# A change to a kernel

A Trainium2 kernel in raw Bass. Each change is traced through the code before it is run; then its result is given, and at the end why.

## The inputs

From the reference program:

~~~python
D_MODEL = 2048
BATCH = 1
SEQ = 256
DEPTH = 1
BRANCH_W = D_MODEL // 2
N_BRANCHES = 3
CONV_A_WIDTH = 31
ATT_PATTERNS = ((128, 1), (512, 4), (2048, 16))
ATT_GROUPS = len(ATT_PATTERNS)
ATT_HEADS = 8
ATT_HEAD_DIM = BRANCH_W // ATT_HEADS
ATT_W = ATT_GROUPS * ATT_HEADS * ATT_HEAD_DIM
ATT_BLOCK = 128
CONV_C_WIDTH = 3
OFF_Q = 2 * BRANCH_W
OFF_K = OFF_Q + ATT_W
OFF_V = OFF_K + ATT_W
OFF_C = OFF_V + ATT_W
OFF_G = OFF_C + 3 * BRANCH_W
N_IN = OFF_G + N_BRANCHES * D_MODEL
MOE_EXPERTS = 64
MOE_TOPK = 8
MOE_GROUPS = 8
MOE_TOPK_GROUPS = 4
MOE_FFN = D_MODEL // 8
MOE_SHARED_FFN = MOE_FFN
MOE_ROUTED_SCALE = 2.5
MOE_BLOCK = 128
LN_EPS = 1e-5
NEG_INF = -1e30
kernel_name = "hybrid_gated_conformer_dilated_shortconv_moe"
_drawn_inputs = setup_inputs
def setup_inputs(seed: int = 0) -> dict:
    key = jax.random.key(seed)
    ks = jax.random.split(key, 21)
    L, D, F = DEPTH, D_MODEL, MOE_FFN
    beta = (8.0 * DEPTH) ** -0.25
    def nrm(k, shape, scale):
        return jax.random.normal(k, shape, jnp.float32) * scale
    return {
        "x": nrm(ks[0], (BATCH, SEQ, D), 1.0),
        "w_in": nrm(ks[1], (L, D, N_IN), D ** -0.5),
        "conv_a_w": nrm(ks[2], (L, CONV_A_WIDTH, BRANCH_W), CONV_A_WIDTH ** -0.5),
        "conv_a_b": nrm(ks[3], (L, BRANCH_W), 0.01),
        "ln_a_g": 1.0 + nrm(ks[4], (L, BRANCH_W), 0.01),
        "ln_a_b": nrm(ks[5], (L, BRANCH_W), 0.01),
        "conv_c_w": nrm(ks[6], (L, CONV_C_WIDTH, BRANCH_W), CONV_C_WIDTH ** -0.5),
        "w_branch": nrm(ks[7], (L, N_BRANCHES, BRANCH_W, D), BRANCH_W ** -0.5),
        "w_out": nrm(ks[8], (L, D, D), D ** -0.5 * beta),
        "ln1_g": 1.0 + nrm(ks[9], (L, D), 0.01),
        "ln1_b": nrm(ks[10], (L, D), 0.01),
        "router_w": nrm(ks[11], (L, D, MOE_EXPERTS), D ** -0.5),
        "router_bias": nrm(ks[12], (L, MOE_EXPERTS), 0.01),
        "w_gate": nrm(ks[13], (L, MOE_EXPERTS, D, F), D ** -0.5),
        "w_up": nrm(ks[14], (L, MOE_EXPERTS, D, F), D ** -0.5),
        "w_down": nrm(ks[15], (L, MOE_EXPERTS, F, D), F ** -0.5 * beta),
        "ws_gate": nrm(ks[16], (L, D, MOE_SHARED_FFN), D ** -0.5),
        "ws_up": nrm(ks[17], (L, D, MOE_SHARED_FFN), D ** -0.5),
        "ws_down": nrm(ks[18], (L, MOE_SHARED_FFN, D), MOE_SHARED_FFN ** -0.5 * beta),
        "ln2_g": 1.0 + nrm(ks[19], (L, D), 0.01),
        "ln2_b": nrm(ks[20], (L, D), 0.01),
    }
def setup_inputs(seed=0):
    import zlib
    import numpy as np
    out = dict(_drawn_inputs(seed))
    spreads = {}
    factors = {'conv_a_b': 3.419, 'ln_a_g': 4.488, 'ln_a_b': 10.77, 'ln2_g': 33.893, 'ln2_b': 33.377}
    for name, (base, spread) in spreads.items():
        noise = np.random.default_rng([zlib.crc32(name.encode()), seed]).standard_normal(out[name].shape)
        drawn = base * np.exp(spread * noise) if base else spread * noise
        out[name] = __import__('jax').numpy.asarray(drawn.astype(out[name].dtype))
    for name, factor in factors.items():
        out[name] = (out[name] * factor).astype(out[name].dtype)
    return out
~~~

## The kernel

This version passes the check below. Parts that the changes do not touch are left out, as marked.

~~~python
from contextlib import ExitStack
import concourse.bass as bass
from concourse import mybir
P = 128
F32 = mybir.dt.float32
F32R = mybir.dt.float32r
I32 = mybir.dt.int32
U32 = mybir.dt.uint32
ACT = mybir.ActivationFunctionType
ALU = mybir.AluOpType
AX_X = mybir.AxisListType.X
KB = 1024
N_GROUPS_ATT = 3
# ... lines 14 to 25 left out
class Unit:
    def __init__(self, base, length, i, j):
        self.n = base + length * i + j
        self.ring = j % 4
        self.bank = j % 2
        self.half = j % 2
        self.raw = (j // 2) % 2
        self.raw_count = base // 4 + (length // 4) * i + j // 4 + 1
        self.bank_count = base // 2 + (length // 2) * i + j // 2
        self.first = isinstance(i, int) and base + length * i + j < 4
        self.first_bank = isinstance(i, int) and base + length * i + j < 2
class ExpertUnit:
    def __init__(self, first, q, c, j):
        self.n = 24 * q + c
        self.ring = c % 4
        self.loads = 6 * q + (c - first) // 4 + 1
        self.j = j
def build(nc, x, w_in, conv_a_w, conv_a_b, ln_a_g, ln_a_b, conv_c_w, w_branch, w_out, ln1_g, ln1_b,
# ... lines 44 to 46 left out
    TOK = x.shape[1]
# ... lines 48 to 50 left out
    CT = C // P
    TAPS_A = conv_a_w.shape[1]
    TAPS_C = conv_c_w.shape[1]
    HEADS = CT
    ATT_W = N_GROUPS_ATT * C
# ... lines 56 to 58 left out
    E = w_gate.shape[1]
# ... lines 60 to 68 left out
    HALF = HEADS // 2
# ... lines 70 to 72 left out
    with ctx:
        base0 = -(-nc.sbuf_base // 32) * 32
        def at(name, shape, dt, kb):
            return nc.alloc_sbuf_tensor_at(name, shape, dt, offset=base0 + int(kb * KB))
# ... lines 77 to 87 left out
        q_k = at("q_k", [P, 2 * N_GROUPS_ATT, HALF, TOK], F32, 128)
        q_t, k_t = q_k[:, 0:N_GROUPS_ATT, :, :], q_k[:, N_GROUPS_ATT:, :, :]
        v_rows = at("v_rows", [P, N_GROUPS_ATT, HALF, TT, P], F32, 152)
        merged = at("merged", [P, KT, TOK], F32, 128)
        branch_hi = at("branch_hi", [P, CT, TOK], F32R, 144)
        branch_lo = at("branch_lo", [P, CT, TOK], F32R, 152)
        a_mean = at("a_mean", [P, TOK], F32, 160)
        a_rstd = at("a_rstd", [P, TOK], F32, 161)
        branch = at("branch", [P, 3, CT, TOK], F32, 164)
        att_p = [at(f"att_p{r}", [P, N_GROUPS_ATT * 2 * P], F32, 180 + 3 * r) for r in range(2)]
# ... lines 98 to 104 stand in the diff
        gates = at("gates", [P, CT, TOK], F32, 197)
        zeros = at("zeros", [P, 512], F32, 186)
        par = at("par", [P, CT, N_PAR], F32, 205)
        ident = at("ident", [P, P], F32, 206.25)
        ones = at("ones", [P, P], F32, 206.75)
        tiny = at("tiny", [P, 64], F32, 207.25)
        jobs = at("jobs", [P, 1], I32, 207.59375)
        neg_max = [tiny[:, r:r + 1] for r in range(2)]
# ... lines 113 to 157 left out
        masked = at("masked", [P, TT, E], F32, 197.5)
# ... lines 159 to 171 left out
        stats = at("stats", [P, TT, 4, 6], F32, 204.625)
        before = at("before", [P, P], F32, 205)
        my_row = at("my_row", [P, TT, TOPK], F32, 206)
        my_idx = at("my_idx", [P, TT, TOPK], U32, 206.0625)
        my_w = at("my_w", [P, TT, TOPK], F32, 206.125)
        ps_proj = [nc.alloc_psum_tensor(f"ps_proj{r}", [P, 512], F32) for r in range(2)]
        ps_s = [nc.alloc_psum_tensor(f"ps_s{r}", [P, 1024], F32) for r in range(2)]
# ... lines 179 to 184 stand in the diff
        out2 = out[0]
        w_in_v = w_in[0].rearrange("(t p) c -> p t c", p=P)
        w_branch_v = w_branch[0].rearrange("n (t p) c -> p (n t) c", p=P)
        w_out_v = w_out[0].rearrange("(t p) c -> p t c", p=P)
        gate_v = w_gate[0].rearrange("e (p t) f -> e p (t f)", p=P)
        up_v = w_up[0].rearrange("e (p t) f -> e p (t f)", p=P)
        down_v = w_down[0].rearrange("e (t p) c -> e p t c", p=P)
# ... lines 192 to 194 left out
        s_x, s_par, s_const, s_residue, s_turned, s_xhi, s_xlo = map(sem, (
            "s_x", "s_par", "s_const", "s_residue", "s_turned", "s_xhi", "s_xlo"))
# ... lines 197 to 199 left out
        s_scored, s_masked, s_exp, s_norm, s_pturn, s_pt, s_av, s_att = map(sem, (
            "s_scored", "s_masked", "s_exp", "s_norm", "s_pturn", "s_pt", "s_av", "s_att"))
# ... lines 202 to 210 left out
        s_w = [sem(f"s_w{r}") for r in range(4)]
        s_select, s_gathered, s_xthi, s_xtlo, s_sig, s_hidden, s_hturned, s_hthi, s_htlo, s_y, s_yw = map(sem, (
            "s_select", "s_gathered", "s_xthi", "s_xtlo", "s_sig", "s_hidden", "s_hturned", "s_hthi", "s_htlo",
            "s_y", "s_yw"))
        s_mine, s_ln2p, s_done, s_used, s_turned_par, s_par_t, s_jobs = map(sem, (
            "s_mine", "s_ln2p", "s_done", "s_used", "s_turned_par", "s_par_t", "s_jobs"))
        s_jobsel, s_turning = map(sem, ("s_jobsel", "s_turning"))
# ... lines 218 to 224 stand in the diff
                                ("cb", CT // 4, 4), ("gb", 6, 12), ("out", KT // 4, 4)):
            segs.append(seg(name, n, length, units))
            units += n * length
        at_seg = {s["name"]: s for s in segs}
        BASE_OUT = at_seg["out"]["base"]
        def chunk(name, i, c):
            if name in ("qk0", "v0", "qk1", "v1"):
                first = {"qk": 0, "v0": 6, "v1": 6}[name if name in ("v0", "v1") else "qk"]
                col = OFF_Q + first * C + i * C + int(name[-1]) * (C // 2) + c * 256
            elif name == "aval":
                col = i * 512 + c * 256
            elif name == "agate":
                col = C + i * 512 + c * 256
            elif name in ("cb", "cc", "ch"):
                col = OFF_C + ("cb", "cc", "ch").index(name) * C + i * 512 + c * 256
# ... lines 240 to 248 left out
        def raw_half(u, w):
            if w:
                return raw[u.raw][:, :].rearrange("p (t c) -> p t c", t=CT)[:, :, u.half * 256:u.half * 256 + 256]
            return raw[u.raw][:, :].rearrange("p (t c) -> p t c", t=KT)[:, :, u.half * P:u.half * P + P]
# ... lines 253 to 256 left out
        def pair_out(j):
            if j // 2 == 0:
                return ps_s[0][:, 512 * (j % 2):512 * (j % 2) + 2 * P]
            return ps_proj[j % 2][:, 0:2 * P]
        def stream(eng, per_unit, evacuate, after=lambda name, i, j: None):
            prev = None
            for s in segs:
                def body(i, s=s, prev=prev):
                    for j in range(s["len"]):
                        u = Unit(s["base"], s["len"], i, j)
                        per_unit(s["name"], i, j, u)
                        if j >= 3:
                            evacuate(s["name"], i, j - 3, Unit(s["base"], s["len"], i, j - 3))
                        elif not (isinstance(i, int) and i == 0):
                            jj = s["len"] + j - 3
                            evacuate(s["name"], i - 1, jj, Unit(s["base"], s["len"], i - 1, jj))
                        elif prev is not None:
                            jj = prev["len"] + j - 3
# ... lines 275 to 286 stand in the diff
        JOB = LAST_DOWN + 2
        assert units % 4 == 0
        def expert_unit(q, k, j):
            if isinstance(q, int) and q == 0 and k == 0:
                return ExpertUnit(units, 0, FIRST + j, j)
            return ExpertUnit(units, q, FIRST - 2 + 6 * k + j, j)
        def experts_stream(eng, per_unit, event):
# ... lines 294 to 296 left out
            def body(q, before):
                todo = before + [(q, k, j) for k, j in steps(q)]
                for at_unit in range(len(before), len(todo)):
                    qq, k, j = todo[at_unit]
                    per_unit(qq, k, expert_unit(qq, k, j))
                    if at_unit >= 3:
                        qq, k, j = todo[at_unit - 3]
                        event(qq, k, expert_unit(qq, k, j))
            tail = steps(1)[-3:]
            body(0, [])
            with eng.Fori(1, QUADS - 1) as q:
                body(q, [(q - 1, k, j) for k, j in tail])
            body(QUADS - 1, [(QUADS - 2, k, j) for k, j in tail])
# ... lines 310 to 312 left out
        def evacuated(eng, name):
            for r in range(2):
                eng.wait_ge(s_ev[r], at_seg[name]["base"] // 2)
        def layer_norm_rows(eng, g, b, n):
# ... lines 317 to 319 left out
            eng.wait_ge(s_dve, dve_done(8))
            for tt in range(TT):
                nc.vector.bn_aggr(mean_var[:, tt, :], stats[:, tt, :, :]).then_inc(s_dve, 1)
            eng.wait_ge(s_dve, dve_done(2))
            nc.vector.tensor_scalar(var_eps, mean_var[:, :, 1], LN_EPS, None, ALU.add).then_inc(s_var, 1)
            eng.wait_ge(s_std, n + 1)
            nc.vector.reciprocal(rstd, std).then_inc(s_dve, 1)
            eng.wait_ge(s_dve, dve_done(1))
            for tt in range(TT):
                nc.vector.tensor_scalar(acc[:, tt, :], acc[:, tt, :], mean_var[:, tt, 0:1], rstd[:, tt:tt + 1],
                                        ALU.subtract, ALU.mult).then_inc(s_dve, 1)
                eng.wait_ge(s_dve, dve_done(1))
                if tt == 0:
                    eng.wait_ge(s_ln2p if n else s_lnp, 32)
# ... lines 334 to 343 left out
        def _(sp):
            for s in segs:
                def body(i, s=s):
                    for c in range(s["len"] // 2):
                        u = Unit(s["base"], s["len"], i, 2 * c)
                        if not u.first:
                            sp.wait_ge(s_lo, u.n - 2)
                        if s["name"] == "gb" and c >= 4:
                            dst = raw[u.raw][:, :].rearrange("p (t c) -> p t c", t=CT)
                        else:
                            dst = raw[u.raw][:, :].rearrange("p (t c) -> p t c", t=KT)
                        sp.dma_start(dst, chunk(s["name"], i, c)).then_inc(s_raw[u.raw], 16)
                body(0)
                with sp.Fori(1, s["n"]) as i:
                    body(i)
# ... lines 359 to 374 left out
            with sp.Fori(0, MAX_JOBS // 4) as i:
# ... lines 376 to 387 left out
        def _(pool):
            pool.memset(ident[:, :], 0.0).then_inc(s_pool, 1)
            pool.memset(ones[:, :], 1.0).then_inc(s_const, 1)
            pool.wait_ge(s_pool, pool_done(1))
            pool.affine_select(out=ident[:, :], in_=ident[:, :], compare_op=ALU.not_equal, fill=1.0, base=0,
                               pattern=[[-1, P]], channel_multiplier=1).then_inc(s_const, 1)
            pool.iota(dist[:, :], pattern=[[-1, 2 * P]], base=P, channel_multiplier=1).then_inc(s_const, 1)
            pool.memset(a_pad[:, :, 0:TAPS_A - 1], 0.0).then_inc(s_const, 1)
            pool.wait_ge(s_residue, 3)
            for g in range(N_GROUPS_ATT):
                m = mask[:, g, :, :].rearrange("p a b -> p (a b)")
                pool.affine_select(out=m, in_=m, compare_op=ALU.is_ge, fill=MASKED, base=P,
# ... lines 400 to 402 left out
            pool.affine_select(out=m, in_=m, compare_op=ALU.is_ge, fill=MASKED, base=0,
                               pattern=[[1, 2 * P]], channel_multiplier=-1).then_inc(s_const, 1)
# ... lines 405 to 407 left out
                pool.wait_ge(s_mm, 2 * n + 1)
                row = E * SLOTS + n * P
                pool.dma_start(y_dram[row:row + P, :].rearrange("p (b c) -> p b c", c=512),
                               zeros[:, :].unsqueeze(1).to_broadcast([P, D // 512, 512])).then_inc(s_cleared, 16)
            for j in range(CT):
                pool.wait_ge(s_asig, j + 1)
                row = a_pad[:, j, TAPS_A - 1:]
# ... lines 415 to 421 stand in the diff
                w = 4 * i + k
                pool.wait_ge(s_gated, w + 1)
                if not (isinstance(w, int) and w == 0):
                    pool.wait_ge(s_added, w)
                m = merged[:, bass.ds((i % 2) * CT + 2 * k, 2), :]
                pool.tensor_tensor(m, m, gated[k % 2][:, :, :], ALU.add).then_inc(s_added, 1)
            for k in range(4):
                add_branch(0, k)
            with pool.Fori(1, 6) as i:
# ... lines 431 to 438 left out
            pool.iota(iota_slot[:, :], pattern=[[1, TOK]], base=0, channel_multiplier=0,
                      allow_small_or_imprecise_dtypes=True).then_inc(s_tab, 1)
            pool.iota(row_base[:, :], pattern=[[SLOTS, E]], base=1, channel_multiplier=0,
                      allow_small_or_imprecise_dtypes=True).then_inc(s_tab, 1)
            pool.iota(tok_no, pattern=[[P, TT]], base=0, channel_multiplier=1,
# ... lines 444 to 446 left out
            pool.affine_select(out=before[:, :], in_=before[:, :], compare_op=ALU.is_ge, fill=0.0, base=-1,
# ... lines 448 to 456 left out
            with pool.Fori(0, E) as e:
# ... lines 458 to 462 left out
            with pool.Fori(0, MAX_JOBS) as i:
# ... lines 464 to 480 left out
        def _(act):
# ... lines 482 to 486 left out
            for n in range(8):
                act.wait_ge(s_turned, n + 1)
                tt, t = n // 4, n % 4 * 4
                nc.scalar.activation(x_hi[:, t:t + 4, tt * P:(tt + 1) * P],
                                     turn_ring[n % 2].rearrange("p (t c) -> p t c", t=4), ACT.Copy).then_inc(s_xhi, 1)
            def split(name, i, j, u):
                if u.half == 0:
                    act.wait_ge(s_raw[u.raw], 16 * u.raw_count)
                if not u.first:
                    act.wait_ge(s_mm, u.n - 3)
                w = wide(name, j)
                nc.scalar.activation(tiles(w_hi, u, w), raw_half(u, w), ACT.Copy).then_inc(s_hi, 1)
            def evacuate(name, i, j, u):
                if name in ("ch", "cb", "out") or wide(name, j):
# ... lines 501 to 503 left out
                if name in ("qk0", "qk1"):
                    both = q_k[:, bass.ds(i, 1), j, :]
                    ins = nc.scalar.activation(both.rearrange("p a c -> p (a c)"), ps, ACT.Copy)
                elif name in ("v0", "v1"):
                    m = j // 2 * 2
                    dst = v_rows[:, bass.ds(i, 1), m:m + 2, j % 2, :].rearrange("p a h c -> p (a h) c")
                    ins = nc.scalar.activation(dst, pair_out(j).rearrange("p (h c) -> p h c", h=2), ACT.Copy)
                elif name == "aval":
                    dst = a_pad[:, bass.ds(4 * i + j, 1), TAPS_A - 1:].rearrange("p a c -> p (a c)")
                    if j == 0 and isinstance(i, int):
                        act.wait_ge(s_const, 4)
                    ins = nc.scalar.activation(dst, ps, ACT.Copy)
                elif name == "agate":
# ... lines 517 to 524 left out
                elif name == "cc":
                    if j == 0 and isinstance(i, int):
                        act.wait_ge(s_const, 6)
                    dst = c_pad[:, bass.ds(4 * i + j, 1), TAPS_C - 1:].rearrange("p a c -> p (a c)")
                    ins = nc.scalar.activation(dst, ps, ACT.Copy)
                else:
                    if j == 0 and not (isinstance(i, int) and i == 0):
                        act.wait_ge(s_gated, 4 * i)
                    elif j == 0:
# ... lines 534 to 568 stand in the diff
                if first and last and name == "cb":
                    act.wait_ge(s_avar, 1)
                    nc.scalar.activation(a_rstd[:, :], a_mean[:, :], ACT.Sqrt).then_inc(s_astd, 1)
                    act.wait_ge(s_anorm, 1)
                    for c in range(CT):
                        nc.scalar.activation(branch[:, 0, c, :], branch[:, 0, c, :], ACT.Silu,
                                             scale=par[:, c, TAPS_A + 1:TAPS_A + 2],
                                             bias=par[:, c, TAPS_A + 2:TAPS_A + 3]).then_inc(s_aout, 1)
                if name == "gb" and j == 6:
                    if first:
                        act.wait_ge(s_aout, CT)
                        evacuated(act, "gb")
                    nc.scalar.activation(branch_hi[:, :, :],
                                         branch[:, bass.ds(i // 2, 1), :, :].rearrange("p n t c -> p (n t) c"),
                                         ACT.Copy).then_inc(s_brhi, 1)
                if name == "out" and first and j == 2:
                    act.wait_ge(s_added, 24)
                    for c in range(4):
                        nc.scalar.activation(merged_hi[:, 4 * c:4 * c + 4, :], merged[:, 4 * c:4 * c + 4, :],
                                             ACT.Copy).then_inc(s_mhi, 1)
            stream(act, split, evacuate, after)
            def expert_split(u):
                act.wait_ge(s_w[u.ring], 16 * u.loads)
                act.wait_ge(s_mm, u.n - 3)
                nc.scalar.activation(w_hi[:, u.ring, :], exp_raw[u.ring][:, :], ACT.Copy).then_inc(s_hi, 1)
            def take_gathered(g):
                for t in range(KT // 2):
                    act.wait_ge(s_gathered, KT * g + 2 * t + 1)
                    nc.scalar.activation(xt_hi[:, 2 * t:2 * t + 2, :].rearrange("p a c -> p (a c)"),
                                         gathered[2 * t % 3], ACT.Copy).then_inc(s_xthi, 1)
# ... lines 599 to 609 left out
            for tt in range(TT):
                act.wait_ge(s_ln, tt + 1)
                nc.scalar.activation(h_hi[:, tt, :].rearrange("p (t q) -> p t q", t=KT),
                                     acc[:, tt, :].rearrange("p (q t) -> p t q", t=KT), ACT.Copy).then_inc(s_hhi, 1)
# ... lines 614 to 616 left out
            nc.scalar.activation(scores[:, :, :], ps_s[1][:, 0:TT * E].rearrange("p (a e) -> p a e", a=TT),
# ... lines 618 to 623 left out
            nc.scalar.activation(sh_ht_hi[:, :, :], turn_ring[0].rearrange("p (f c) -> p f c", f=FT),
                                 ACT.Copy).then_inc(s_shthi, 1)
            def take_hidden(e, r):
                act.wait_ge(s_hturned, e + 2)
                nc.scalar.activation(ht_hi[r][:, :, :], turn_ring[0][:, 0:FT * SLOTS].rearrange("p (f c) -> p f c", f=FT),
                                     ACT.Copy).then_inc(s_hthi, 1)
            def take_rows(e, n):
# ... lines 631 to 633 left out
                for half in range(2):
                    nc.scalar.activation(y_rows[:, half * 1024:(half + 1) * 1024], down_out[half][0:SLOTS, :],
                                         ACT.Copy).then_inc(s_y, 1)
# ... lines 637 to 654 left out
            with act.Fori(0, MAX_JOBS // 4) as i:
# ... lines 656 to 669 left out
        def _(dve):
            dve.wait_ge(s_const, 4)
# ... lines 672 to 679 left out
            for r in range(2):
                dve.wait_ge(s_turned_par, r + 1)
                nc.vector.tensor_copy(par[:, 4 * r:4 * r + 4, :],
                                      ps_s[1][:, r * 512:r * 512 + 4 * N_PAR].rearrange("p (a b) -> p a b", b=N_PAR)
# ... lines 684 to 695 left out
                                        ALU.subtract).then_inc(s_lo, 1)
            def evacuate(name, i, j, u):
                if not (name in ("ch", "cb", "out") or wide(name, j)):
                    return
                dve.wait_ge(s_mm, u.n + 1)
                if name == "ch":
                    n = 4 * i + j
# ... lines 703 to 708 stand in the diff
                    dve.wait_ge(s_ev[u.bank], u.bank_count + 1)
                    y = branch[:, 2, bass.ds(n, 1), :].rearrange("p a c -> p (a c)")
                    for k in range(TAPS_C):
                        v = c_pad[:, bass.ds(n, 1), k:k + TOK].rearrange("p a c -> p (a c)")
                        w = par[:, bass.ds(n, 1), TAPS_A + 3 + k:TAPS_A + 4 + k].rearrange("p a c -> p (a c)")
                        if k == 0:
                            ins = nc.vector.tensor_scalar(y, v, w, None, ALU.mult)
# ... lines 716 to 719 left out
                elif name == "cb":
                    y = branch[:, 2, bass.ds(4 * i + j, 1), :].rearrange("p a c -> p (a c)")
# ... lines 722 to 728 left out
                else:
                    k = j - 8
                    w = 4 * i + k
                    if not (isinstance(w, int) and w < 2):
                        dve.wait_ge(s_added, w - 1)
                    if k == 0:
                        dve.wait_ge(s_ev[0], u.bank_count)
                        dve.wait_ge(s_ev[1], u.bank_count)
                    nc.vector.tensor_tensor(gated[k % 2][:, :, :].rearrange("p a c -> p (a c)"), ps_proj[u.bank][:, :],
                                            gates[:, 2 * k:2 * k + 2, :].rearrange("p a c -> p (a c)"),
# ... lines 739 to 747 stand in the diff
                    p = att_p[r][:, 0:3 * kt * P].rearrange("p (g k) -> p g k", g=N_GROUPS_ATT)
                    m = mask[:, :, 2 - kt:2, :].rearrange("p g a b -> p g (a b)")
                    nc.vector.tensor_tensor_reduce(p, ps_s[r][:, 0:3 * kt * P].rearrange("p (g k) -> p g k", g=N_GROUPS_ATT),
# ... lines 751 to 763 stand in the diff
                    nc.vector.tensor_scalar(att_p[r][:, 0:3 * kt * P], att_p[r][:, 0:3 * kt * P], row_rcp[r], None,
                                            ALU.mult).then_inc(s_norm, 1)
            def conv_tap(tap, const):
                if const and tap == 0:
                    dve.wait_ge(s_glu, CT)
                    dve.wait_ge(s_par_t, 2)
                else:
                    dve.wait_ge(s_conv, CT * tap)
                for c in range(CT):
                    v = a_pad[:, c, bass.ds(tap, TOK)]
                    w = par[:, c, bass.ds(tap, 1)]
                    y = branch[:, 0, c, :]
                    if const and tap == 0:
                        ins = nc.vector.tensor_scalar(y, v, w, par[:, c, TAPS_A:TAPS_A + 1], ALU.mult, ALU.add)
                    else:
                        ins = nc.vector.scalar_tensor_tensor(out=y, in0=v, scalar=w, in1=y, op0=ALU.mult, op1=ALU.add)
# ... lines 780 to 795 stand in the diff
                    dve.wait_ge(s_dve, dve_done(1))
                    nc.vector.tensor_tensor(branch[:, 0, :, :], branch[:, 0, :, :],
                                            a_mean[:, :].unsqueeze(1).to_broadcast([P, CT, TOK]),
                                            ALU.subtract).then_inc(s_acent, 1)
                if first and j == 3 and name == "cb":
                    dve.wait_ge(s_asum, 2)
                    nc.vector.tensor_scalar(a_mean[:, :], ps_s[0][:, 512:512 + TOK], 1.0 / C, LN_EPS, ALU.mult,
# ... lines 803 to 806 left out
                    nc.vector.tensor_tensor(branch[:, 0, :, :], branch[:, 0, :, :],
                                            a_mean[:, :].unsqueeze(1).to_broadcast([P, CT, TOK]),
                                            ALU.mult).then_inc(s_anorm, 1)
                if name == "gb" and j == 6:
                    dve.wait_ge(s_brhi, i + 1)
                    nc.vector.tensor_tensor(branch_lo[:, :, :],
                                            branch[:, bass.ds(i // 2, 1), :, :].rearrange("p n t c -> p (n t) c"),
                                            branch_hi[:, :, :].bitcast(F32), ALU.subtract).then_inc(s_brlo, 1)
                if name == "out" and first and j == 2:
# ... lines 816 to 881 left out
            step(nc.vector.tensor_tensor(by_group(masked), by_group(choice), spread(group_in), ALU.mult))
            step(nc.vector.tensor_tensor(by_group(masked), by_group(masked), spread(group_out), ALU.add))
            batch(nc.vector.max(best[:, tt, :], masked[:, tt, :]) for tt in range(TT))
            batch(nc.vector.match_replace(left[:, tt, :], best[:, tt, :], masked[:, tt, :], CHOSEN) for tt in range(TT))
# ... lines 886 to 889 left out
            step(nc.vector.tensor_tensor(slot_of[:, :, :], slot_of[:, :, :],
                                         ps_s[1][:, 512:512 + TT * E].rearrange("p (a e) -> p a e", a=TT), ALU.add))
            nc.vector.tensor_copy(count_of[:, :], ps_s[1][:, 512 + TT * E:512 + (TT + 1) * E]).then_inc(s_counted, 1)
# ... lines 893 to 909 left out
            for tt in range(TT):
                dve.wait_ge(s_shd, tt + 1)
                for half in range(2):
                    cols = acc[:, tt, half * 1024:(half + 1) * 1024]
                    nc.vector.scalar_tensor_tensor(out=cols, in0=cols, scalar=ALPHA, in1=down_out[half][:, :],
                                                   op0=ALU.mult, op1=ALU.add).then_inc(s_shacc, 1)
            def outputs_of_tokens():
# ... lines 917 to 943 left out
                step(nc.vector.tensor_scalar(masked[:, :, :], slot_of[:, :, :], float(SLOTS), None, ALU.is_ge))
                step(nc.vector.tensor_tensor(masked[:, :, :], masked[:, :, :],
# ... lines 946 to 948 left out
                step(nc.vector.tensor_tensor(row_of[:, :, :], row_of[:, :, :], masked[:, :, :], ALU.add))
# ... lines 950 to 961 left out
            def event(q, k, u):
                e = 4 * q + k
                first = isinstance(q, int) and q == 0
# ... lines 965 to 974 left out
                if u.j == 4 and k == 2 and first:
# ... lines 976 to 979 left out
            with dve.Fori(0, MAX_JOBS // 4) as i:
                with dve.If(n_jobs > 4 * i):
                    for k in range(4):
                        e = dve.value_load(job_expert[0:1, bass.ds(4 * i + k, 1)], min_val=0, max_val=E - 1)
                        first = dve.value_load(job_first[0:1, bass.ds(4 * i + k, 1)], min_val=0,
                                               max_val=(BLOCKS - 1) * SLOTS)
                        for tt in range(TT):
                            ins = nc.vector.tensor_scalar(select[:, tt, k * SLOTS:(k + 1) * SLOTS],
                                                          iota_slot[:, bass.ds(first, SLOTS)],
# ... lines 989 to 1010 left out
        def _(pe):
            pe.wait_ge(s_const, 2)
            pe.wait_ge(s_par, 16 * 5)
            for r in range(2):
                for c in range(4):
                    ins = pe.transpose(ps_s[1][:, r * 512 + c * N_PAR:r * 512 + (c + 1) * N_PAR],
                                       par_rows[:, (4 * r + c) * P:(4 * r + c + 1) * P], ident[0:N_PAR, 0:N_PAR])
                ins.then_inc(s_turned_par, 1)
            def turn_tokens(rows, first, seen, seen_base):
                for n in range(8):
# ... lines 1021 to 1023 left out
                    for k in range(4):
                        ins = pe.transpose(turn_ring[n % 2][:, k * P:(k + 1) * P],
                                           rows[:, tt, (t + k) * P:(t + k + 1) * P], ident[:, :])
# ... lines 1027 to 1030 left out
            def multiply(name, i, j, u):
                if by_pair(name) and j % 2 == 0:
                    return
                pe.wait_ge(s_lo, u.n + 1)
                if by_pair(name):
                    for r in range(2):
                        pe.wait_ge(s_ev[r], u.bank_count - 1)
                elif not u.first_bank:
                    pe.wait_ge(s_ev[u.bank], u.bank_count)
                w = wide(name, j)
                hi, lo = tiles(w_hi, u, w), tiles(w_lo, u, w)
                ps = ps_proj[u.bank]
                if w:
                    if j == 8:
                        pe.wait_ge(s_brlo, i + 1)
                    for half in range(2):
                        n = 0
                        for t in range(CT):
                            for a, b in ((hi, branch_hi), (hi, branch_lo), (lo, branch_hi)):
                                ins = pe.matmul(ps[:, half * TOK:(half + 1) * TOK], a[:, t, half * P:(half + 1) * P],
                                                b[:, t, :], start=(n == 0), stop=(n == 3 * CT - 1))
                                n += 1
                elif by_pair(name):
                    hi, lo = (a[:, u.ring - 1:u.ring + 1, :].rearrange("p r (t c) -> p r t c", t=KT) for a in (w_hi, w_lo))
                    m_hi, m_lo = (merged_hi, merged_lo) if name == "out" else (x_hi, x_lo)
                    if name == "out" and j == 1 and isinstance(i, int):
                        pe.wait_ge(s_mlo, 4)
                    for tt in range(TT):
                        n = 0
                        for t in range(KT):
                            for a, b in ((m_hi, hi), (m_hi, lo), (m_lo, hi)):
                                ins = pe.matmul(pair_out(j - 1 + tt), a[:, t, tt * P:(tt + 1) * P], b[:, :, t, :],
                                                start=(n == 0), stop=(n == 3 * KT - 1))
                                n += 1
                    ins.then_inc(s_mm, 2)
                    return
                else:
                    n = 0
                    for t in range(KT):
                        for a, b in ((hi, x_hi), (hi, x_lo), (lo, x_hi)):
# ... lines 1071 to 1127 stand in the diff
                    for r, h in enumerate((h_hi, h_lo)):
                        m = 2 * t + r
                        if m >= 3:
                            pe.wait_ge(s_xtlo if (m - 3) % 2 else s_xthi, KT // 2 * g + (m - 3) // 2 + 1)
                        for a in range(2):
                            for tt in range(TT):
                                c = (2 * t + a) * P
# ... lines 1135 to 1159 left out
            for tt in range(TT):
                for t in range(KT):
                    for x in (xt_hi, xt_lo):
                        ins = pe.matmul(ps_s[1][:, tt * E:(tt + 1) * E], x[:, t, tt * P:(tt + 1) * P].bitcast(F32),
# ... lines 1164 to 1169 left out
            count = lambda k: ps_s[1][:, 512 + k * E:512 + (k + 1) * E]
# ... lines 1171 to 1176 left out
            for f in range(FT):
                for tt in range(TT):
                    ins = pe.transpose(turn_ring[0][:, f * TOK + tt * P:f * TOK + (tt + 1) * P],
                                       hidden[tt][:, f * P:(f + 1) * P], ident[:, :])
# ... lines 1181 to 1198 left out
            def turn_hidden(e, r):
# ... lines 1200 to 1203 left out
                for f in range(FT):
                    ins = pe.transpose(turn_ring[0][:, f * SLOTS:(f + 1) * SLOTS], hidden[r][0:SLOTS, f * P:(f + 1) * P],
                                       ident[0:SLOTS, 0:SLOTS])
# ... lines 1207 to 1243 left out
            with pe.Fori(0, MAX_JOBS // 4) as i:
# ... lines 1245 to 1282 left out
~~~

## The check

Each version is built for the chip and then run in the instruction-level simulator with its race detector on. The run must end, and the outputs must be finite and agree with the reference within bounds. A version can fail by a data race, a semaphore race, a deadlock, NaN or inf, wrong values, a read of memory that it has not written, or a refusal by the build. The simulator fills memory that was never written with NaN and refuses most reads of bytes that still belong to an earlier tile.

## Change 1, to the kernel above

~~~diff
--- before.py
+++ after.py
@@ -98,7 +98,7 @@
         a_pad = at("a_pad", [P, CT, TAPS_A - 1 + TOK], F32, 188)
         c_pad = at("c_pad", [P, CT, TAPS_C - 1 + TOK], F32, 188)
         gated = [at(f"gated{r}", [P, 2, TOK], F32, 188 + 2 * r) for r in range(2)]
-        p_t = at("p_t", [P, 2 * N_GROUPS_ATT, P], F32, 197)
+        p_t = [at("p_t0", [P, N_GROUPS_ATT, P], F32, 203), at("p_t1", [P, 2 * N_GROUPS_ATT, P], F32, 197)]
         mask = at("mask", [P, N_GROUPS_ATT, 2, P], F32, 200)
         a_sig = [at(f"a_sig{r}", [P, TOK], F32, 203 + r) for r in range(2)]
         a_sq = at("a_sq", [P, CT, TOK], F32, 197)
@@ -179,6 +179,8 @@
         ps_t = nc.alloc_psum_tensor("ps_t", [P, 1024], F32)
         turn_ring = [ps_s[0][:, 0:512], ps_s[0][:, 512:1024]]
         down_out = [ps_s[1], ps_t]
+        turned_p = [ps_s[0][:, 512:1024], ps_t[:, 0:768]]
+        attended = [ps_t[:, 768:768 + P], ps_t[:, 768 + P:768 + 2 * P]]
         gathered = [ps_s[0][:, 0:512], ps_s[0][:, 512:1024], ps_proj[0][:, :]]
         y_dram = nc.dram_tensor("y_dram", ((E + MAX_JOBS) * SLOTS, D), F32, kind="Internal").ap()
         x2 = x[0]
@@ -218,7 +220,7 @@
         s_got = [sem(f"s_got{r}") for r in range(N_GATHER)]
         s_pool, s_dve, s_zeros, s_cleared = map(sem, ("s_pool", "s_dve", "s_zeros", "s_cleared"))
         def seg(name, n, length, base):
-            return {"name": name, "n": n, "len": length, "base": base}
+            return {"name": name, "n": n, "len": length, "base": base, "unroll": name in ("aval", "cc")}
         segs, units = [], 0
         for name, n, length in (("qk0", 6, 4), ("v0", 3, 4), ("aval", CT // 4, 4), ("agate", CT // 4, 4),
                                 ("qk1", 6, 4), ("v1", 3, 4), ("cc", CT // 4, 4), ("ch", CT // 4, 4),
@@ -275,12 +277,15 @@
                             evacuate(prev["name"], prev["n"] - 1, jj, Unit(prev["base"], prev["len"], prev["n"] - 1, jj))
                         after(s["name"], i, j)
                 body(0)
-                with eng.Fori(1, s["n"]) as i:
-                    body(i)
+                if s["unroll"]:
+                    for i in range(1, s["n"]):
+                        body(i)
+                else:
+                    with eng.Fori(1, s["n"]) as i:
+                        body(i)
                 prev = s
             for j in range(prev["len"] - 3, prev["len"]):
                 evacuate(prev["name"], prev["n"] - 1, j, Unit(prev["base"], prev["len"], prev["n"] - 1, j))
-        JOBS = 2 * HALF
         SHARED = units
         FIRST = SHARED + 6
         LAST_DOWN = FIRST + 4 + 6 * (E - 1)
@@ -415,7 +420,7 @@
                 pool.tensor_tensor(row, row, a_sig[j % 2][:, :], ALU.mult).then_inc(s_glu, 1)
             pool.wait_ge(s_conv, CT * TAPS_A)
             pool.memset(c_pad[:, :, 0:TAPS_C - 1], 0.0).then_inc(s_const, 1)
-            pool.wait_ge(s_att, 2 * JOBS)
+            pool.wait_ge(s_att, 4 * HALF)
             pool.memset(merged[:, :, :], 0.0).then_inc(s_pool, 1)
             pool.wait_ge(s_pool, pool_done(1))
             def add_branch(i, k):
@@ -534,35 +539,41 @@
                         act.wait_ge(s_aout, CT)
                     ins = nc.scalar.activation(gates[:, j, :], ps, ACT.Sigmoid)
                 ins.then_inc(s_ev[u.bank], 1)
-            def attention(half):
-                def exps(job):
-                    r, w = job % 2, N_GROUPS_ATT * P * (job % 2 + 1)
-                    n = JOBS * half + job
+            def exps(half, head):
+                for r in range(2):
+                    n = 2 * (HALF * half + head) + r
+                    w = N_GROUPS_ATT * P * (r + 1)
                     act.wait_ge(s_masked, n + 1)
                     nc.scalar.activation(att_p[r][:, 0:w], att_p[r][:, 0:w], ACT.Exp, bias=neg_max[r],
                                          accum_out=row_sum[r]).then_inc(s_exp, 1)
-                exps(0)
-                for job in range(JOBS):
-                    n = JOBS * half + job
-                    kt = job % 2 + 1
-                    if job + 1 < JOBS:
-                        exps(job + 1)
+            def take_probs(half, head):
+                for r in range(2):
+                    n = 2 * (HALF * half + head) + r
                     act.wait_ge(s_pturn, n + 1)
-                    if n >= 1:
-                        act.wait_ge(s_av, n)
-                    nc.scalar.activation(p_t[:, 0:3 * kt, :],
-                                         ps_t[:, 0:3 * kt * P].rearrange("p (a b) -> p a b", b=P),
+                    if HALF * half + head:
+                        act.wait_ge(s_av, HALF * half + head)
+                    nc.scalar.activation(p_t[r][:, :, :],
+                                         turned_p[r][:, 0:3 * (r + 1) * P].rearrange("p (a b) -> p a b", b=P),
                                          ACT.Copy).then_inc(s_pt, 1)
-                    act.wait_ge(s_av, n + 1)
-                    nc.scalar.activation(branch[:, 1, HALF * half + job // 2, (job % 2) * P:(job % 2 + 1) * P],
-                                         ps_t[:, 768:768 + P], ACT.Copy).then_inc(s_att, 1)
+            def take_values(half, head):
+                act.wait_ge(s_av, HALF * half + head + 1)
+                for r in range(2):
+                    nc.scalar.activation(branch[:, 1, HALF * half + head, r * P:(r + 1) * P], attended[r],
+                                         ACT.Copy).then_inc(s_att, 1)
+            def attend(half, w):
+                if 5 <= w < 5 + HALF:
+                    exps(half, w - 5)
+                if 6 <= w < 6 + HALF:
+                    take_probs(half, w - 6)
+                if 7 <= w < 7 + HALF:
+                    take_values(half, w - 7)
             def after(name, i, j):
                 first = isinstance(i, int) and i == 0
                 last = j == 3
-                if first and last and name == "aval":
-                    attention(0)
-                if first and last and name == "cc":
-                    attention(1)
+                if name in ("aval", "cc"):
+                    attend(int(name == "cc"), 4 * i + j)
+                if name in ("agate", "ch") and first:
+                    attend(int(name == "ch"), 8 + j)
                 if first and last and name == "ch":
                     act.wait_ge(s_acent, 1)
                     nc.scalar.activation(a_sq[:, :, :], branch[:, 0, :, :], ACT.Square).then_inc(s_asq, 1)
@@ -703,6 +714,7 @@
                     if j == 0 and isinstance(i, int):
                         evacuated(dve, "ch")
                         dve.wait_ge(s_const, 6)
+                        dve.wait_ge(s_pturn, 4 * HALF)
                         dve.wait_ge(s_cleared, 16 * (MAX_JOBS // 2))
                     dst = c_pad[:, bass.ds(n, 1), TAPS_C - 1:].rearrange("p a c -> p (a c)")
                     nc.vector.tensor_tensor(dst, ps_proj[u.bank][:, 0:TOK], dst, ALU.mult).then_inc(s_ev[u.bank], 1)
@@ -739,9 +751,11 @@
                                             ALU.mult).then_inc(s_gated, 1)
                     dve.wait_ge(s_gated, w + 1)
                     dve.sem_inc(s_ev[u.bank], 1)
-            def attention(half):
-                def masked(job):
-                    n, r, kt = JOBS * half + job, job % 2, job % 2 + 1
+            def softmax(half, head):
+                for r in range(2):
+                    n, kt = 2 * (HALF * half + head) + r, r + 1
+                    if n == 0:
+                        dve.wait_ge(s_const, 5)
                     dve.wait_ge(s_scored, n + 1)
                     if n >= 2:
                         dve.wait_ge(s_pturn, n - 1)
@@ -751,13 +765,8 @@
                                                    m, SCALE, NEG, ALU.add, ALU.max, row_max[r]).then_inc(s_dve, 1)
                     dve.wait_ge(s_dve, dve_done(1))
                     nc.vector.tensor_scalar(neg_max[r], row_max[r], -1.0, None, ALU.mult).then_inc(s_masked, 1)
-                if half == 0:
-                    dve.wait_ge(s_const, 5)
-                masked(0)
-                for job in range(JOBS):
-                    n, r, kt = JOBS * half + job, job % 2, job % 2 + 1
-                    if job + 1 < JOBS:
-                        masked(job + 1)
+                for r in range(2):
+                    n, kt = 2 * (HALF * half + head) + r, r + 1
                     dve.wait_ge(s_exp, n + 1)
                     nc.vector.reciprocal(row_rcp[r], row_sum[r]).then_inc(s_dve, 1)
                     dve.wait_ge(s_dve, dve_done(1))
@@ -780,16 +789,16 @@
                     ins.then_inc(s_conv, 1)
             def after(name, i, j):
                 first = isinstance(i, int) and i == 0
-                if first and j == 3 and name == "aval":
-                    attention(0)
+                if name in ("aval", "cc") and 5 <= 4 * i + j:
+                    softmax(int(name == "cc"), 4 * i + j - 5)
+                if name in ("agate", "ch") and first and j == 0:
+                    softmax(int(name == "ch"), HALF - 1)
                 if name == "qk1" and (j == 3 or not first):
                     conv_tap(4 * i + j - 3, first)
                 if name == "v1" and first:
                     conv_tap(21 + j, False)
                 if name == "v1" and not first and j < 3:
                     conv_tap(25 + 3 * (i - 1) + j, False)
-                if first and j == 3 and name == "cc":
-                    attention(1)
                 if first and j == 3 and name == "ch":
                     dve.wait_ge(s_asum, 1)
                     nc.vector.tensor_scalar(a_mean[:, :], ps_s[0][:, 0:TOK], 1.0 / C, None, ALU.mult).then_inc(s_dve, 1)
@@ -1071,57 +1080,68 @@
                             ins = pe.matmul(ps[:, 0:TOK], a[:, t, :], b[:, t, :], start=(n == 0), stop=(n == 3 * KT - 1))
                             n += 1
                 ins.then_inc(s_mm, 1)
-            def attention(half):
-                def score(job):
-                    n, r, kt, head = JOBS * half + job, job % 2, job % 2 + 1, job // 2
+            def scores_of(half, head):
+                for kt in (1, 2):
+                    n = 2 * (HALF * half + head) + kt - 1
                     if n >= 2:
                         pe.wait_ge(s_masked, n - 1)
                     for g in range(N_GROUPS_ATT):
-                        ins = pe.matmul(ps_s[r][:, g * kt * P:(g + 1) * kt * P],
+                        ins = pe.matmul(ps_s[kt - 1][:, g * kt * P:(g + 1) * kt * P],
                                         q_t[:, g, head, (kt - 1) * P:kt * P], k_t[:, g, head, 0:kt * P],
                                         start=True, stop=True)
                     ins.then_inc(s_scored, 1)
-                evacuated(pe, "aval" if half == 0 else "cc")
-                score(0)
-                for job in range(JOBS):
-                    n, r, kt, head = JOBS * half + job, job % 2, job % 2 + 1, job // 2
-                    if job + 1 < JOBS:
-                        score(job + 1)
+            def turn_probs(half, head):
+                for kt in (1, 2):
+                    n = 2 * (HALF * half + head) + kt - 1
                     pe.wait_ge(s_norm, n + 1)
-                    if n >= 1:
-                        pe.wait_ge(s_pt, n)
-                        pe.wait_ge(s_att, n)
+                    if n >= 2:
+                        pe.wait_ge(s_pt, n - 1)
+                        pe.wait_ge(s_att, 2 * (HALF * half + head))
                     for m in range(3 * kt):
-                        ins = pe.transpose(ps_t[:, m * P:(m + 1) * P], att_p[r][:, m * P:(m + 1) * P], ident[:, :])
+                        ins = pe.transpose(turned_p[kt - 1][:, m * P:(m + 1) * P], att_p[kt - 1][:, m * P:(m + 1) * P],
+                                           ident[:, :])
                     ins.then_inc(s_pturn, 1)
+            def values(half, head):
+                for kt in (1, 2):
+                    n = 2 * (HALF * half + head) + kt - 1
                     pe.wait_ge(s_pt, n + 1)
                     for m in range(3 * kt):
-                        ins = pe.matmul(ps_t[:, 768:768 + P], v_rows[:, m // kt, head, m % kt, :], p_t[:, m, :],
+                        ins = pe.matmul(attended[kt - 1], v_rows[:, m // kt, head, m % kt, :], p_t[kt - 1][:, m, :],
                                         start=(m == 0), stop=(m == 3 * kt - 1))
-                    ins.then_inc(s_av, 1)
+                ins.then_inc(s_av, 1)
             def channel_sum(src, col):
                 for c in range(CT):
                     ins = pe.matmul(ps_s[0][:, col:col + TOK], ones[:, :], src[:, c, :], start=(c == 0), stop=(c == CT - 1))
                 ins.then_inc(s_asum, 1)
-            def between(name):
-                if name == "aval":
-                    attention(0)
-                if name == "cc":
-                    attention(1)
-                if name == "ch":
+            def before_unit(name, w):
+                if name in ("aval", "cc"):
+                    half = int(name == "cc")
+                    if 3 <= w < 3 + HALF:
+                        if w == 3:
+                            evacuated(pe, name)
+                        scores_of(half, w - 3)
+                    if 4 <= w < 4 + HALF:
+                        turn_probs(half, w - 4)
+                if name == "ch" and w == 0:
                     pe.wait_ge(s_conv, CT * TAPS_A)
                     channel_sum(branch[:, 0, :, :], 0)
-                if name == "cb":
+                if name == "cb" and w == 0:
                     pe.wait_ge(s_asq, 1)
                     channel_sum(a_sq, 512)
+            def after_unit(name, w):
+                if name in ("aval", "cc") and 4 <= w < 4 + HALF:
+                    values(int(name == "cc"), w - 4)
             for s in segs:
-                for j in range(s["len"]):
-                    if j == 3:
-                        between(s["name"])
-                    multiply(s["name"], 0, j, Unit(s["base"], s["len"], 0, j))
-                with pe.Fori(1, s["n"]) as i:
+                name = s["name"]
+                for i in range(s["n"] if s["unroll"] else 1):
                     for j in range(s["len"]):
-                        multiply(s["name"], i, j, Unit(s["base"], s["len"], i, j))
+                        before_unit(name, 4 * i + j)
+                        multiply(name, i, j, Unit(s["base"], s["len"], i, j))
+                        after_unit(name, 4 * i + j)
+                if not s["unroll"]:
+                    with pe.Fori(1, s["n"]) as i:
+                        for j in range(s["len"]):
+                            multiply(name, i, j, Unit(s["base"], s["len"], i, j))
             def gather_tokens(g, ready, count):
                 pe.wait_ge(ready, count)
                 for t in range(KT // 2):
~~~

### Trace

1. The hunks in order.
 - `p_t` becomes two buffers, `p_t0` at KB 203 (1.5 KB) and `p_t1` at KB 197 (3 KB).
 - `turned_p` and `attended` are new views of `ps_s[0]` and `ps_t`.
 - `seg` gains `unroll` for aval and cc, and `stream` unrolls those two.
 - `JOBS` is removed, and pool's wait becomes `4 * HALF`.
 - ACT's attention is split into `exps`, `take_probs` and `take_values`, staged by `attend(half, w)`.
 - DVE adds `dve.wait_ge(s_pturn, 4 * HALF)` in ch. Its softmax is per head and called from `after`.
 - PE has `scores_of`, `turn_probs` and `values`, called around `multiply`. `s_av` now counts heads, not jobs.

2. Sizes. C is 1024, so CT = 8, HEADS = 8 and HALF = 4. aval has n = 2 trips of 4, so w = 0..7, and the tail in agate takes w = 8..11. With `s_pt` at two per head and `s_att` at two per head, pool's `4 * HALF` = 16 matches 8 heads by 2. The old value was 2·JOBS = 16, so the count agrees.

3. Does `p_t0` (203 to 204.5) collide with `a_sig` (203 to 205)? The agate evacuation of unit 0 comes at j = 3, while `take_values(0, 3)` comes at w = 10, agate j = 2. It waits `act.wait_ge(s_av, HALF * half + head + 1)` = 4 on the same queue. PE's last read of `p_t0` for that half comes before that increment, so the first `a_sig` write is behind it. `p_t1` (197 to 200) ends where `mask` begins.

4. Operands. Transposes and matmuls write PSUM from SBUF operands, and ACT reads PSUM; all are legal. `turned_p[0]` is the second bank of `ps_s[0]`, apart from the scores in columns 0:384. A score matmul with kt = 2 writes 256 columns at 0, 256 and 512, each within one bank. Each transpose is 128 columns wide, aligned within its bank.

5. PE for head 0, half 0. Before w = 3 comes `scores_of(0, 0)`, `s_scored` = 2. Before w = 4 comes `scores_of(0, 1)`, then `turn_probs(0, 0)`. The scores of head 1 need `s_masked` 1 and 2, and the transposes need `s_norm` 1 and 2. Both come from DVE's `softmax(0, 0)` at 4i + j = 5. Can DVE and ACT reach stage 5 while PE has finished only units 0..3? ACT's split at stage 5 needs `act.wait_ge(s_mm, u.n - 3)`, unit 1 done, and its evacuation of unit 2 needs unit 2 done. Both are met, so `exps(0, 0)` runs and `s_pturn` reaches 2 with no `s_att` needed, since `n >= 2` is false.

6. Head 0 values. PE then multiplies unit 4 and runs `values(0, 0)`. ACT at stage 6 does `exps(0, 1)`, then `take_probs(0, 0)`. `exps(0, 1)` needs DVE's masks for n = 2 and 3, which wait for `s_pturn` 1 and 2; both are reached. `take_probs` brings `s_pt` to 1, then 2. PE writes `attended[0]`, then `attended[1]`, and `s_av` becomes 1.

7. Are bank accesses ordered there? `attended` lies in columns 768:1024 of `ps_t`, its second bank. `turned_p[1]` is `ps_t[:, 0:768]`, so columns 512:768 share that bank. `values` with kt = 1 waits only `pe.wait_ge(s_pt, n + 1)` = 1, while ACT's r = 1 copy still reads `turned_p[1]`. Nothing orders PE's write to `attended[0]` after that read. The Trainium skill's PSUM page says a TensorE write and a ScalarE read on one bank and quadrant at once raise a collision, even at disjoint columns. This is an exposure; whether the two overlap depends on timing.

8. Next head on PE. Before w = 5: `scores_of(0, 2)` needs `s_masked` 3 and 4, which DVE gives at stage 6. Then comes `turn_probs(0, 1)`. For kt = 1, n = 2: it waits `s_norm` 3, `s_pt` 1, and
 `pe.wait_ge(s_att, 2 * (HALF * half + head))` = 2.
 Nothing has yet raised `s_att`. Its increments stand in `take_values`, two per head, so PE needs `take_values(0, 0)` to have run.

9. When does ACT run `take_values(0, 0)`? `if 7 <= w < 7 + HALF: take_values(half, w - 7)` gives w = 7. Can ACT reach stage 7? Its split of unit 7 needs unit 4 done at most, and its evacuation at stage 7 is of unit 4. PE has finished unit 4, so it can. `attend(0, 7)` then runs in this order: `exps(0, 2)`, `take_probs(0, 1)`, `take_values(0, 0)`.

10. `exps(0, 2)` waits `s_masked` ≥ 5. DVE's softmax for head 2, r = 0 has n = 4 and waits `dve.wait_ge(s_pturn, n - 1)` = 3. The third `s_pturn` increment is the kt = 1 transpose of `turn_probs(0, 1)`, the very instruction held in step 8. So PE waits for ACT's `s_att`, ACT waits for DVE's `s_masked`, and DVE waits for PE's `s_pturn`.

11. Could another order break the cycle? Without the DVE leg, `take_probs(0, 1)` waits `act.wait_ge(s_pturn, n + 1)` with n = 2, again 3, and it too precedes `take_values(0, 0)` on ACT. Two independent cycles therefore pass through the same PE wait. `attend` at w = 6 only reaches `exps(0, 1)` and `take_probs(0, 0)`, and no earlier call fires `take_values`. Each engine follows its own program order, so no schedule escapes. In the removed code, ACT did the job's `s_att` copy before taking the next job's `s_pturn`, so the same kind of PE wait was satisfiable there.

12. Remaining places. In ch, `dve.wait_ge(s_pturn, 4 * HALF)` = 16 equals 8 heads by 2 and would guard `branch[:, 2]` (KB 180 to 188) against `att_p` reads. The `s_av` wait in `take_probs`, at the global head index, matches one increment per head. None of these is reached.

13. Forecast. The wait cycle at head 1 of the first half holds on every schedule: PE stands at `s_att` ≥ 2, ACT at `s_masked` ≥ 5, DVE at `s_pturn` ≥ 3. The bank exposure of step 7 comes slightly earlier in program order but rests on overlap and on the detector comparing whole banks. It ranks second. The run is expected to stop in a deadlock.

Verdict before the run: it deadlocks (chance of passing: 3 in 100).

### Result

The version failed with a data race.

~~~text
PsumBankConflict: PSUM bank conflict (core 0): PE WRITE(ps_t) and the earlier Activation READ(ps_t) both use PSUM bank 7, partitions 0-31, and nothing orders them: the earlier instruction is Activation instruction #103 and engine PE is only synchronized with Activation instructions through #102.
Prior Instruction I-1526 : ACT Activation wait:S[s_pturn]>=2 out=[dt.float32@p_t1_74_set:[[768, 128], [1, 768]]] in=[dt.float32@ps_t_set:[[1024, 128], [1, 768]], 0, 1, 0] func=ActivationFunctionType.Copy  update:S[s_pt]++1
Current Instruction I-6823 :  PE Matmult wait:S[s_pt]>=1 out=[dt.float32@ps_t_set+768:[[1024, 128], [1, 128]]] in=[dt.float32@p_t0_73_set:[[384, 128], [1, 128]], dt.float32@v_rows_60_set:[[3072, 128], [1, 128]]] start_tensor_calc=True stop_tensor_calc=False tile_size=(128, 128) tile_position=(0, 0) 
~~~

## Trying a fix

Step 7 found this: in bank 7, `values` waits only `s_pt` >= 1 while Activation #103 still reads `ps_t`. The repair tried here waits for both copies of the head; it also breaks steps 8 to 11's deadlock, by `take_values` first in `attend`.

~~~diff
--- before.py
+++ after.py
@@ -562,10 +562,10 @@
                                          ACT.Copy).then_inc(s_att, 1)
             def attend(half, w):
+                if 7 <= w < 7 + HALF:
+                    take_values(half, w - 7)
                 if 5 <= w < 5 + HALF:
                     exps(half, w - 5)
                 if 6 <= w < 6 + HALF:
                     take_probs(half, w - 6)
-                if 7 <= w < 7 + HALF:
-                    take_values(half, w - 7)
             def after(name, i, j):
                 first = isinstance(i, int) and i == 0
@@ -1103,7 +1103,6 @@
                     ins.then_inc(s_pturn, 1)
             def values(half, head):
+                pe.wait_ge(s_pt, 2 * (HALF * half + head + 1))
                 for kt in (1, 2):
-                    n = 2 * (HALF * half + head) + kt - 1
-                    pe.wait_ge(s_pt, n + 1)
                     for m in range(3 * kt):
                         ins = pe.matmul(attended[kt - 1], v_rows[:, m // kt, head, m % kt, :], p_t[kt - 1][:, m, :],
~~~

With `s_pt` at two per head, PE writes `attended` only after both copies. At w = 7, `take_values(0, 0)` needs only `s_av` 1, already given after unit 4; `s_att` 2 then frees `turn_probs(0, 1)`, and the same spacing serves later heads, tail included. The stronger wait could close a new cycle, but `take_probs` needs only transposes that precede it. The remaining risk is an overlap of the new `p_t0` or another buffer in left-out lines. Chance of passing: 84 in 100.

The patched version passed the check.

The run confirms both hunks together, in the simulator and not on a chip; neither was run alone, so the reordering's need rests on the printed waits. The wait cures the fault and gives up only the overlap of the kt = 1 matmuls with the second copy. The forecast's "`take_probs` needs only transposes" is false: after the first head it also waits for `s_av`, given by the previous head's `values`.

## Why change 1 failed

The rule is one PSUM bank and 32-partition quadrant, two engines, no order, disjoint columns included. Before the change, each job's single copy preceded its values matmul, so the wait covered every earlier read of that bank. By the Trainium skill's PSUM page, a chip is exposed too: a TensorE write overlapping a ScalarE read in one bank and quadrant raises a collision and can return wrong data. No run here shows whether the two accesses overlap on a chip, but no wait prevents it.

The trace in hindsight. Step 7 had the exact pair and rightly said that nothing orders it; that the overlap "depends on timing" is true as well. Step 13 went wrong: it ranked the pair below the deadlock because it "rests on overlap", and forecast a deadlock. The missing order does not depend on timing: the first `s_pt` increment never covers the second copy. And `values(0, 0)` precedes `turn_probs(0, 1)`, where the cycle sits, on PE's queue, so the race is met first.



The deadlock of steps 8 to 11 holds by the printed waits, though no run reached it. The patched version does not have it: `attend` calls `take_values` before `exps` and `take_probs`, so `s_att` reaches 2 first.

To carry over. When a change puts several copies out of PSUM ahead of one run of matmuls, check that the wait before a matmul into any of those banks counts the last copy reading that bank in the same quadrants, disjoint columns included. Rank an unordered pair by its place in program order against any deadlock, not by whether the two accesses happen to overlap.
